# A change to a kernel

A Trainium2 kernel in Tile. Each change is traced through the code before it is run; then its result is given, and at the end why.

## The inputs

From the reference program:

~~~python
D_MODEL = 1024
BATCH = 1
SEQ = 512
DEPTH = 1
CHUNK = 64
N_META = 16
PAD_FRONT = CHUNK - N_META
SSD_EXPAND = 2
SSD_INNER = SSD_EXPAND * D_MODEL
SSD_HEAD_DIM = 64
SSD_HEADS = SSD_INNER // SSD_HEAD_DIM
SSD_GROUPS = 8
SSD_HPG = SSD_HEADS // SSD_GROUPS
SSD_STATE = 128
SSD_CONV = 4
SSD_GN = SSD_GROUPS * SSD_STATE
SSD_XBC = SSD_INNER + 2 * SSD_GN
POOL_WIDTH = D_MODEL
POOL_WINDOWS = (2, 4, 8, 16)
POOL_GROUPS = len(POOL_WINDOWS)
POOL_GROUP_DIM = POOL_WIDTH // POOL_GROUPS
N_BRANCH = 2
COL_Z = 0
COL_XBC = COL_Z + SSD_INNER
COL_DT = COL_XBC + SSD_XBC
COL_POOL = COL_DT + SSD_HEADS
COL_GATE = COL_POOL + POOL_WIDTH
IN_COLS = COL_GATE + N_BRANCH * D_MODEL
N_EXPERTS = 16
N_EXPERT_GROUPS = 4
EXPERTS_PER_GROUP = N_EXPERTS // N_EXPERT_GROUPS
TOP_K = 2
D_EXPERT = 512
DN_ALPHA = (2.0 * DEPTH) ** 0.25
DN_BETA = (8.0 * DEPTH) ** -0.25
LN_EPS = 1e-5
RMS_EPS = 1e-5
kernel_name = "hybrid_ssd_pool_moe_deepnorm"
~~~

The reference program's inputs, by name, type and shape:

~~~text
x: float32 [1, 512, 1024]
meta_tokens: float32 [16, 1024]
ln_in_g: float32 [1024]
ln_in_b: float32 [1024]
w_router: float32 [1024, 16]
w_in: float32 [1, 1024, 9248]
conv_w: float32 [1, 4, 4096]
conv_b: float32 [1, 4096]
dt_bias: float32 [1, 32]
a_log: float32 [1, 32]
d_skip: float32 [1, 32]
ssd_norm_w: float32 [1, 2048]
w_ssd_out: float32 [1, 2048, 1024]
w_pool: float32 [1, 4, 256, 256]
pool_scale: float32 [1, 1024]
b_gate: float32 [1, 2048]
w_out: float32 [1, 1024, 1024]
ln1_g: float32 [1, 1024]
ln1_b: float32 [1, 1024]
w_exp_gate: float32 [1, 16, 1024, 512]
w_exp_up: float32 [1, 16, 1024, 512]
w_exp_down: float32 [1, 16, 512, 1024]
ln2_g: float32 [1, 1024]
ln2_b: float32 [1, 1024]
~~~

## The kernel

This version passes the check below. Parts that the changes do not touch are left out, as marked.

~~~python
import itertools
import math
from contextlib import ExitStack
import concourse.bass as bass
import concourse.tile as tile
from concourse import mybir
from concourse._compat import with_exitstack
from concourse.masks import make_identity
F32 = mybir.dt.float32
F32R = mybir.dt.float32r
BF = mybir.dt.bfloat16
I32 = mybir.dt.int32
U32 = mybir.dt.uint32
AF = mybir.ActivationFunctionType
OP = mybir.AluOpType
AX = mybir.AxisListType
ENG = mybir.EngineType
D = 1024
NM = 16
S = 512
# ... lines 21 to 27 left out
COL_X = INNER
# ... lines 29 to 33 left out
NE = 16
# ... lines 35 to 39 left out
NT = S // 128
NX = 10
CAP = 96
# ... lines 43 to 73 left out
class InOrder:
    def __init__(self, tc, eng):
        self.tc, self.eng = tc, eng
    def __getattr__(self, name):
        f = getattr(self.eng, name)
        return lambda *a, **k: self.tc.keep_in_program_order(f(*a, **k))
@with_exitstack
def hybrid_kernel(ctx, tc, x, meta_tokens, ln_in_g, ln_in_b, w_router, w_in, conv_w, conv_b,
# ... lines 82 to 84 left out
    V, A, G, T, Q = nc.vector, nc.scalar, nc.gpsimd, nc.tensor, nc.sync
# ... lines 86 to 92 left out
    consts = ctx.enter_context(tc.tile_pool(name="consts", bufs=1))
    dram = ctx.enter_context(tc.tile_pool(name="dram", bufs=1, space=bass.MemoryType.DRAM))
# ... lines 95 to 100 left out
    h1_dram = dram.tile([S, D], F32, name="h1_dram")
    s_dram = dram.tile([4, 128, 2, S], F32, name="s_dram")
    o_dram = dram.tile([S, D], F32, name="o_dram")
# ... lines 104 to 107 left out
    G.affine_select(out=mask, in_=mask, pattern=[[1, 128]], compare_op=OP.is_ge, fill=0.0,
                    base=0, channel_multiplier=-1)
# ... lines 110 to 114 left out
    G.affine_select(out=tri, in_=onesb, pattern=[[1, 128]], compare_op=OP.is_ge, fill=0.0,
                    base=-1, channel_multiplier=-1)
    exact = dict(allow_small_or_imprecise_dtypes=True)
    iota_r = consts.tile([128, 128], F32, name="iota_r")
    G.iota(iota_r, pattern=[[1, 128]], base=0, channel_multiplier=0, **exact)
    tokc = consts.tile([128, NT], F32, name="tokc")
    G.iota(tokc, pattern=[[128, NT]], base=-FAR, channel_multiplier=1, **exact)
    tokf = consts.tile([128, NT], F32, name="tokf")
    G.iota(tokf, pattern=[[128, NT]], base=0, channel_multiplier=1, **exact)
    rev4 = consts.tile([128, 4], F32, name="rev4")
    G.iota(rev4, pattern=[[-1, 4]], base=4, channel_multiplier=0, **exact)
# ... lines 126 to 139 left out
    wsl = consts.tile([128, NE], F32, name="wsl")
    ixq = [consts.tile([128, NE], I32, name=f"ixq{i}") for i in range(2)]
    wq = [consts.tile([128, NE], F32, name=f"wq{i}") for i in range(2)]
    rest = consts.tile([128, NT], I32, name="rest")
# ... lines 144 to 154 left out
    def rsqrt_steps(r, u, hv, src, scale, eps):
        yield V.tensor_scalar(hv, src, 0.5 * scale, 0.5 * eps, op0=OP.mult, op1=OP.add)
        yield V.tensor_scalar(r.bitcast(I32), hv.bitcast(I32), -0.5, SEED, op0=OP.mult, op1=OP.add)
        for _ in range(3):
# ... lines 159 to 163 left out
            if r.shape[1] == 1:
                yield V.tensor_scalar(r, u, -1.5, r, op0=OP.add, op1=OP.mult)
            else:
                yield V.scalar_tensor_tensor(r, u, -1.5, r, op0=OP.add, op1=OP.mult)
    def run(steps):
        for _ in steps:
            pass
    def weave(*steps):
        steps = list(steps)
        while steps:
            steps = [s_ for s_ in steps if next(s_, None) is not None]
    def ln_stats(pool, v, rows=128, e=LN_EPS):
        st = pool.tile([128, 2, 6], F32, name="st", tag="st", bufs=2)
        for i in range(2):
            V.bn_stats(st[:rows, i, :], v[:rows, i * 512:(i + 1) * 512])
        return ln_scale(pool, st, rows, e)
    def ln_scale(pool, st, rows=128, e=LN_EPS, between=None):
        mv = pool.tile([128, 8], F32, name="mv", tag="mv", bufs=2)
        mean, var, r, u, nb, hv = (mv[:rows, i:i + 1] for i in range(6))
        V.bn_aggr(mv[:rows, 0:2], st[:rows])
# ... lines 184 to 199 left out
    def halves(shape):
        nsp[0] += 1
        return [wsp.tile(list(shape), F32R, name=n, tag=n + "3" if o and nsp[0] % 3 == 0 else n,
                         bufs=1 if o and nsp[0] % 3 == 0 else 2) for n, o in zip(("wh", "wl"), third)]
    def split(src, n=1, E=None, copies=None):
        wh, wl = halves(src.shape)
        split_to(wh, wl, src, n, E, copies)
        return wh, wl
    def split_to(wh, wl, src, n=1, E=None, copies=None):
        m = src.shape[1] // n
        for i in range(n):
            c = slice(i * m, (i + 1) * m)
            if copies is None:
                A.copy(wh[:, c], src[:, c])
            elif i == 0:
                A.copy(wh, src)
            (E[i] if E else V).tensor_sub(wl[:, c], src[:, c], wh[:, c])
# ... lines 217 to 220 left out
    def gather(dst, src, ix):
        n = ix.shape[0]
        return G.indirect_dma_start(out=dst[:n], out_offset=None, in_=src, in_offset=off(ix), **lim(src))
    with ExitStack() as p1:
        hH = hpool.tile([128, KT, L], F32R, name="hH")
        hL = [hpool.tile([128, n, L], F32R, name=f"hL{u}") for u, n in enumerate((4, 2, 2))]
        hH, hL = [hH[:, k, :] for k in range(KT)], [t[:, k, :] for t, n in zip(hL, (4, 2, 2)) for k in range(n)]
# ... lines 228 to 234 left out
        for i in range(NPRE):
            t = grp.tile([128, L + 3], F32, name=f"pre{i}", bufs=1)
            G.memset(t[:, 0:3], 0.0)
            pre.append(t)
# ... lines 239 to 249 left out
        def proj(ps, wh, wl, j=0):
            n = 0
            cs = slice(j * 128, (j + 1) * 128)
            for k in range(KT):
                for w, h in ((wh, hH), (wh, hL), (wl, hH)):
# ... lines 255 to 258 left out
        def proj_half(ps, wh, wl, j, i):
            cs = slice(j * 128, (j + 1) * 128)
            n = 0
            for k in range(KT):
                for w, h in ((wh, hH), (wh, hL), (wl, hH)):
# ... lines 264 to 266 left out
        def proj512(ps, wh, wl, j=0):
            n = 0
            cs = slice(j * 128, (j + 1) * 128)
            for k in range(KT):
                for w, h in ((wh, hH), (wh, hL), (wl, hH)):
# ... lines 272 to 275 left out
        def conv(ps, ct, o):
            p = pre[npre[0] % NPRE]
            npre[0] += 1
            A.copy(p[:, 3:].rearrange("p (i c) -> p i c", i=2), ps[:, :, :HF])
            V.tensor_scalar(o, p[:, 0:L], cwc[:, ct:ct + 1], None, op0=OP.mult)
            for k in range(1, 4):
                V.scalar_tensor_tensor(o, p[:, k:k + L], cwc[:, 32 * k + ct:32 * k + ct + 1], o,
                                       op0=OP.mult, op1=OP.add)
            A.activation(o, o, AF.Silu, bias=col(C_CB + ct))
            return o
        st, yst, yend = {}, {}, {}
        def g_x(g):
            MARK(f"x{g}")
            wh, wl = split(load_win(COL_X + g * 256, 256))
            xs = pair("x")
            for j in range(2):
                ps = mm()
                proj(ps, wh, wl, j)
                conv(ps, 2 * g + j, xs[:, j, :])
            st[g] = [[xs[:, j, :] for j in range(2)]]
        def g_bc(g):
# ... lines 297 to 301 left out
            wh, wl = split(r)
            bc = pair("bc")
            for i in range(2):
                ps = mm()
                proj(ps, wh, wl, i)
                conv(ps, 16 + 8 * i + g, bc[:, i, :])
                st[g].append(bc[:, i, :])
        def g_z(g):
            MARK(f"z{g}")
            wh, wl = split(load_win(g * 256, 256))
            if g + 1 == GROUPS and ZS:
                for j in range(2):
                    ps = ss()
                    proj512(ps, wh, wl, j)
                    A.activation(st[g][3][1][:, j, :], ps, AF.Silu)
                return
            ps = mm()
            for j in range(2):
                proj512(ps[:, j, :], wh, wl, j)
            A.activation(st[g][3][1][:, :2, :], ps, AF.Silu)
# ... lines 322 to 339 left out
        def rows(v, r0, n):
            Q.dma_start(packA[r0:r0 + n, :], flat(v).rearrange("(t p) -> t p", p=128))
        rows(conv_b, C_CB, 32)
        rows(pool_scale, C_PS, 8)
        rows(b_gate, C_BG, 16)
        rows(ssd_norm_w, C_NW, 16)
        rows(ln1_g, C_G1, 8)
        rows(ln1_b, C_B1, 8)
# ... lines 348 to 355 left out
        def evac_h(dst, src, k, n):
            f = hbig("hf", HFB)[:, :n]
            h = hH[k][:, dst:dst + n]
            if k % 4 < EV[0]:
                A.activation(f, src, AF.Identity, bias=col(C_B + k), scale=col(C_G + k))
            else:
                V.tensor_scalar(f, src, col(C_G + k), col(C_B + k), op0=OP.mult, op1=OP.add)
            last_[A] = A.copy(h, f).ins
            E = G if k % 4 < EV[1] else V
            last_[E] = E.tensor_sub(hL[k][:, dst:dst + n], f, h).ins
# ... lines 366 to 370 left out
        def stats(v, n, o):
            s_ = hd.tile([128, 2, 6], F32, name="st", tag="st", bufs=3)
            for h in range(2):
                V.bn_stats(s_[:n, h, :], v[:n, h * 512:(h + 1) * 512])
            V.bn_aggr(o[:n], s_[:n])
        def chain(i, scale):
            yield from rsqrt_steps(rq[i][:, 0], rq[i][:, 1], rq[i][:, 2], ab[i][:, :, 1], scale, LN_EPS)
# ... lines 378 to 381 left out
        V, A, G = (InOrder(tc, e_) for e_ in plain)
        wdr = rawp.tile([128, KT, 4, HEADS], F32, name="raw", tag="raw")
        A.copy(wdr, wdt[:, :, None, :].to_broadcast([128, KT, 4, HEADS]))
        wdt_ = split(wdr.rearrange("p k r c -> p k (r c)"), 1, [G])
        stats(xm, NM, ab[0][:, 2, :])
        stats(xt[0], 128, ab[0][:, 0, :])
        stats(xt[1], 128, ab[0][:, 1, :])
# ... lines 389 to 395 left out
        for t in (2, 3):
# ... lines 397 to 400 left out
            A.activation(nm, nm, AF.Copy, scale=-1.0 / D)
            A.activation(jk, xt[t], AF.Square, bias=nm, accum_out=a_[:, 1:2])
        pd, pp0 = mm(), mm()
        wp0_ = halves((128, KT, 256))
        def split_p0(i):
            c = slice(2 * i, 2 * i + 2)
            A.copy(wp0_[0][:, c], wp0[:, c])
# ... lines 408 to 424 left out
        for t in (2, 3):
            nm, r, nb = sums_[:, t - 2:t - 1], rq[1][:, 0, t - 2:t - 1], rq[1][:, 3, t - 2:t - 1]
            if t == 2:
                V.tensor_mul(nb, nm, r)
                A.activation(xt[t], xt[t], AF.Identity, bias=nb, scale=r)
            else:
                V.tensor_scalar(xt[t], xt[t], nm, r, op0=OP.add, op1=OP.mult)
# ... lines 432 to 438 left out
        V, A, G = plain
# ... lines 440 to 449 left out
        for ins in last_.values():
            after_head.enter_context(tc.issue_after(ins))
# ... lines 452 to 458 left out
        dv, gt = hbig("hf", HFB), hbig("hf", HFB)
        A.activation(dv.rearrange("p (i c) -> p i c", i=2), pd[:, :, :HF], AF.Identity, bias=col(C_DT))
        V.scalar_tensor_tensor(de, dv, -1.0, dv, op0=OP.mult, op1=OP.min)
        A.activation(de, de, AF.Exp)
        V.tensor_scalar(du, de, 1.0, None, op0=OP.add)
        V.tensor_scalar(dd, du, -1.0, None, op0=OP.add)
        A.activation(du, du, AF.Ln)
        V.tensor_mul(du, du, de)
        V.tensor_scalar(dq, dd, 0.0, None, op0=OP.is_equal)
# ... lines 468 to 472 left out
        V.scalar_tensor_tensor(dv, dv, 0.0, du, op0=OP.max, op1=OP.add)
# ... lines 474 to 476 left out
        V.tensor_scalar(de, dv, acol, None, op0=OP.mult)
        chunks = [(0, NM)] + [(NM + 128 * c, 128) for c in range(NT)]
        for c0, n in chunks:
            V.tensor_tensor_scan(du[:, c0:c0 + n], ones[:, :n], de[:, c0:c0 + n], 0.0,
                                 op0=OP.mult, op1=OP.add)
        A.activation(dd, du, AF.Exp)
        for c0, n in chunks:
            A.activation(dq[:, c0:c0 + n], du[:, c0:c0 + n], AF.Exp, scale=-1.0,
                         bias=du[:, c0 + n - 1:c0 + n])
# ... lines 486 to 509 left out
        def gate(c0, b0, sg):
            MARK("gate")
            wh, wl = split(load_win(c0, 256))
            ps = mm()
            for j in range(2):
                proj512(ps[:, j, :], wh, wl, j)
            for j in range(2):
                last_[A] = A.activation(sg[j], ps[:, j, :], AF.Sigmoid, bias=col(b0 + j)).ins
        def g_pool(gi):
# ... lines 519 to 522 left out
            wh, wl = split(r) if gi else wp0_
# ... lines 524 to 526 left out
            for j in range(2):
                if gi or j:
                    ps = mm()
                    proj(ps, wh, wl, j)
# ... lines 531 to 533 left out
                A.copy(p.rearrange("p (i c) -> p i c", i=2), ps[:, :, :HF])
# ... lines 535 to 541 left out
                A.copy(mH[:, j, :], o)
# ... lines 543 to 546 left out
            wh, wl = split(rp)
            for d in range(2):
                ps = ss()
                n = 0
                for j in range(2):
                    for w_, m in ((wh, mH), (wh, mL), (wl, mH)):
                        T.matmul(ps, lhsT=w_[:, j, d * 128:(d + 1) * 128], rhs=m[:, j, :],
                                 start=(n == 0), stop=(n == 5))
                        n += 1
                last_[V] = V.scalar_tensor_tensor(pooled[gi // 2][:, 2 * (gi % 2) + d, :], ps,
                                                  col(C_PS + 2 * gi + d), sg[d], op0=OP.mult, op1=OP.mult).ins
        after_head = ExitStack()
        for ins in last_.values():
            after_head.enter_context(tc.issue_after(ins))
# ... lines 561 to 574 left out
        for i, w in enumerate((wrg, wr[:, 1])):
            V.tensor_reduce(out=wsb[:, i, :], in_=w.rearrange("p k e -> p e k"), op=OP.add, axis=AX.X)
# ... lines 577 to 579 left out
        ck = [slice(NM + c * 128, NM + (c + 1) * 128) for c in range(NT)]
        def heads(v, n=4):
            return v.rearrange("p (h c) -> p h c", h=n)
        def ssd_a(g):
            MARK(f"ssda{g}")
            xs, Bt, Ct = st[g][:3]
# ... lines 586 to 610 left out
            A.copy(Bk, pb)
# ... lines 612 to 616 left out
            A.copy(Bm, pm[:NM, 0:128])
# ... lines 618 to 647 left out
            A.copy(prev[:, 0, :], p[:, 0, :])
# ... lines 649 to 652 left out
            st[g].append((M, ze, X, prev))
        def ssd_b(g):
            MARK(f"ssdb{g}")
            xs, Bt, Ct, (M, ze, X, prev) = st.pop(g)
            zs, ea = ze[:, :2, :], ze[:, 2:, :]
            ys = []
            for j in range(2):
                dg = ss()
                of = ss()
                for c in range(NT):
                    T.matmul(of[:, c * 128:(c + 1) * 128], lhsT=prev[:, c, j * 128:(j + 1) * 128],
# ... lines 664 to 670 left out
                V.tensor_mul(y, of, ea[:, j, :])
                V.scalar_tensor_tensor(y, xs[j][:, NM:], col(C_DS + 2 * g + j), y,
                                       op0=OP.mult, op1=OP.add)
                V.tensor_add(y, y, dg)
                V.tensor_mul(y, y, zs[:, j, :])
                ys.append(y)
# ... lines 677 to 679 left out
            for j in range(2):
                A.activation(sq[j], ys[j], AF.Square)
                nw = col(C_NW + 2 * g + j)
                ends = [A.activation(yH[:, j, :], ys[j], AF.Copy, scale=nw).ins,
                        V.scalar_tensor_tensor(yL[:, j, :], ys[j], nw, yH[:, j, :],
                                               op0=OP.mult, op1=OP.subtract).ins]
            ends.append(V.tensor_add(sq[0], sq[0], sq[1]).ins)
# ... lines 687 to 695 left out
        def g_out(g, wgt=None, ts=range(NT), ps2=()):
            MARK(f"out{g}")
            yH, yL, rstd = yst[g]
            wh, wl = wgt or out_w(g)
            for t, hf in [(t, hf) for t in ts for hf in range(2)]:
                if t in ps2 and hf == 0:
                    p2 = mm()
                ps = p2[:, hf, :] if t in ps2 else ss()
                n = 0
                for j in range(2):
                    for w, y in ((wh, yH), (wl, yH), (wh, yL)):
                        T.matmul(ps, lhsT=y[:, j, t * 128:(t + 1) * 128],
                                 rhs=w[:, j, hf * 512:(hf + 1) * 512], start=(n == 0), stop=(n == 5))
                        n += 1
                a = acc[t][:, hf * 512:(hf + 1) * 512]
                if (t, hf) in POOLED.get(g, ()):
                    f = pre[npre[0] % NPRE][:, :512]
                    npre[0] += 1
                    A.activation(f, ps, AF.Copy, scale=rstd[:, t:t + 1])
# ... lines 715 to 717 left out
                else:
                    last_[V] = V.scalar_tensor_tensor(a, ps, rstd[:, t:t + 1], a, op0=OP.mult, op1=OP.add).ins
# ... lines 720 to 746 left out
        for q in range(4):
            sg = gate_pair(q)
            A.dma_start(sg, s_dram[q])
            sg0.append(sg)
# ... lines 751 to 754 left out
        def wo_half(hf):
            for u in range(2):
                r = rawp.tile([128, 4, 512], F32, name="raw", tag="raw")
                Q.dma_start(r, w_out[0, u * 512:(u + 1) * 512, hf * 512:(hf + 1) * 512]
                            .rearrange("(j p) c -> p j c", p=128))
                if hf:
                    with ExitStack() as late:
                        for ins in yend[GROUPS - 1]:
                            late.enter_context(tc.issue_after(ins))
                        wo[hf].append(wcols(split(r)))
                else:
                    if u:
                        w0 = hpool.tile([128, 4, 512], F32R, name="wo", tag="hL0")
                        w1 = [hpool.tile([128, 2, 512], F32R, name="wo", tag=f"hL{i}") for i in (1, 2)]
                        for i in range(2):
                            c = slice(2 * i, 2 * i + 2)
                            split_to(w0[:, c], w1[i], r[:, c], E=[G])
                        wo[hf].append(wcols([w0]) + [[t[:, k, :] for t in w1 for k in range(2)]])
                    else:
# ... lines 774 to 776 left out
                        wo[hf].append(wcols(w))
        wo_half(0)
        mixT = []
        def mix(t):
            MARK(f"mix{t}")
            c = slice(t * 128, (t + 1) * 128)
            mt = ga.tile([128, 2, KT, 128], F32R, name="mt", tag=("ze", "XP", "yHL", "M")[t])
            mixT.append(mt)
            for i in range(2):
                k4 = slice(4 * i, 4 * i + 4)
# ... lines 787 to 793 left out
                last_[A] = A.copy(mt[:, 0, k4], m).ins
                (G if (t, i) in MS else V).tensor_sub(mt[:, 1, k4], m, mt[:, 0, k4])
        def out_mm(t, hf, stages=None, at=()):
            pso = (ss() if PX == 2 else mm()[:, PX, :]) if (t, hf) == (0, 0) else psC.tile([128, 512], F32, name="pso")
            ops = [(k, w, i) for k in range(KT) for w, i in ((0, 0), (1, 0), (0, 1))]
            for n, (k, w, i) in enumerate(ops):
                for r in [r for m, r in at if m == n]:
                    next(stages[r])
                MARK(f"wo{t}{hf}")
                T.matmul(pso, lhsT=mixT[t][:, i, k, :], rhs=wo[hf][k // 4][w][k % 4],
# ... lines 804 to 816 left out
        lnp = p1.enter_context(tc.tile_pool(name="lnp", bufs=2, reuse_waits="tile"))
        vt = [lnp.tile([128, D], F32, name=f"v{t}", bufs=1) for t in range(NT)]
# ... lines 819 to 822 left out
        wg, wu, wd = w_exp_gate[0], w_exp_up[0], w_exp_down[0]
        order = [g * 4 + k for k in range(4) for g in range(4)]
# ... lines 825 to 829 left out
        with tc.high_priority():
            G_ = InOrder(tc, G)
            for t in range(NT):
                G_.dma_start(vt[t], h_dram[t * 128:(t + 1) * 128, :])
            rows2(G_, first, wu[order[0]], 512)
            G_.dma_start(g1B, bcast_row(ln1_g, D))
            last_[G] = G_.dma_start(b1B, bcast_row(ln1_b, D)).ins
# ... lines 837 to 846 left out
        for r, src, r0 in ((wg_[1], wg[order[0]], 512), (wg_[0], wg[order[0]], 0), (wu_[0], wu[order[0]], 0)):
# ... lines 848 to 852 left out
        def post(t, hf, pso):
            c = slice(hf * 512, (hf + 1) * 512)
            V.scalar_tensor_tensor(vt[t][:, c], vt[t][:, c], ALPHA, pso, op0=OP.mult, op1=OP.add)
            V.bn_stats(sta[t][:, hf, :], vt[t][:, c])
        def rmax(o, i):
            V.tensor_reduce(out=o, in_=i, op=OP.max, axis=AX.X)
        def router(t):
            MARK(f"router{t}")
            v = vt[t]
            hT = lnp.tile([128, KT, 128], F32, name="hT", bufs=1)
            for i in range(2):
# ... lines 864 to 866 left out
                A.copy(hT[:, 4 * i:4 * i + 4, :], p)
# ... lines 868 to 872 left out
            with tc.high_priority(offset=HP1) if t == NT - 1 else ExitStack():
# ... lines 874 to 880 left out
                ex = A.activation(e8, lg.rearrange("p (g e) -> p g e", g=4)[:, :, None, :].to_broadcast([128, 4, 2, 4]),
                             AF.Exp, scale=-1.0, bias=mn)
                exs.append(ex.ins)
                with tc.issue_after(ex.ins):
                    A.activation(v, v, AF.Identity, bias=nb, scale=r)
                if t < NT - 1:
                    G.dma_start(h1_dram[t * 128:(t + 1) * 128, :], h1)
                else:
                    with tc.issue_after(ex.ins):
                        A.dma_start(h1_dram[t * 128:(t + 1) * 128, :], h1)
                e4 = e8[:, :, 0, :]
                ef = e8.rearrange("p g c e -> p g (c e)")
                pr6 = small("pr6", 24).rearrange("p (g e) -> p g e", g=4)
                V.tensor_add(pr6[:, :, 0:4], ef[:, :, 0:4], ef[:, :, 1:5])
                V.tensor_add(pr6[:, :, 4:6], ef[:, :, 0:2], ef[:, :, 2:4])
                gs, gm, gq, gx = small("gs", 4), small("gm"), small("gq", 4), small("gx")
                rmax(gs, pr6)
                rmax(gm, pr6.rearrange("p g e -> p (g e)"))
                V.scalar_tensor_tensor(gq, gs, gm, rev4, op0=OP.is_equal, op1=OP.mult)
                rmax(gx, gq)
                ms = small("ms", NE)
                V.scalar_tensor_tensor(ms.rearrange("p (g e) -> p g e", g=4),
                                       rev4[:, :, None].to_broadcast([128, 4, 4]), gx, e4,
                                       op0=OP.is_equal, op1=OP.mult)
                m8, i8, fi = small("m8", 8), small("i8", 8, U32), small("fi", 2)
                V.max(out=m8, in_=ms)
                V.max_index(out=i8, in_max=m8, in_values=ms)
                V.tensor_copy(fi, i8[:, 0:2])
                oh = [oha[:, t, k, :] for k in range(2)]
                V.tensor_scalar(oh[0], iota_r[:, :NE], fi[:, 0:1], None, op0=OP.is_equal)
                V.scalar_tensor_tensor(ohs[:, t, :], iota_r[:, :NE], fi[:, 1:2], oh[0],
                                       op0=OP.is_equal, op1=OP.add)
# ... lines 913 to 919 stand in the diff
            yield
            MARK(f"router{t}")
            pr = ss()
            for q in range(t):
                T.matmul(pr[:, :NE], lhsT=onesb, rhs=ohs[:, q, :], start=(q == 0), stop=False)
            T.matmul(pr[:, :NE], lhsT=tri, rhs=ohs[:, t, :], start=(t == 0), stop=True)
            R0 = xg1[:, t * 128:(t + 1) * 128]
            e0 = slice(order[0], order[0] + 1)
            with tc.high_priority():
                r0_ins.append(V.scalar_tensor_tensor(R0, iota_r, pr[:, e0], ohs[:, t, e0].to_broadcast([128, 128]),
                                                     op0=OP.is_equal, op1=OP.mult).ins)
            R0s.append(R0)
            yield
            MARK(f"router{t}")
            with tc.high_priority(offset=HP2) if t >= NT - 2 else ExitStack():
                jk = small("jk", 2 * NE)
                den = small("den")
                V.tensor_add(den, m8[:, 0:1], m8[:, 1:2])
                V.reciprocal(den, den)
                V.tensor_scalar(wts[:, t, :], m8[:, 0:2], den, 1.0 / ALPHA, op0=OP.mult, op1=OP.mult)
                for k in range(2):
                    to = small(f"to{k}", 2 * NE)
                    A.activation(to[:, :NE], oh[k], AF.Copy, scale=tokc[:, t:t + 1])
                    A.activation(to[:, NE:], oh[k], AF.Copy, scale=wts[:, t, k:k + 1])
# ... lines 944 to 946 left out
                    R = lnp.tile([128, 128], F32, name="R", tag=f"R{k}", bufs=1)
# ... lines 948 to 950 left out
        def x_out(ps, n):
            for k in range(KT):
                o, p = xT[:, k, :n], ps[k // 4][:, k % 4, :n]
                g, b = (gb1[:, i, k:k + 1] for i in range(2))
                if k < 4:
                    A.activation(o, p, AF.Identity, bias=b, scale=g)
                else:
                    last_[V] = V.tensor_scalar(o, p, g, b, op0=OP.mult, op1=OP.add).ins
        def place(t):
# ... lines 960 to 962 left out
            for k in range(KT):
                T.matmul(xps[k // 4][:, k % 4, :CAP], lhsT=cols2(vt[t], k), rhs=R0s[t][:, :CAP],
                         start=(t == 0 and k % 4 == 0), stop=(t == NT - 1 and k % 4 == 3))
        def quad(p, lhs, rhs, m, **kw):
            for j in range(4):
                last_['PE'] = T.matmul(p[BK * j:BK * (j + 1), m], lhsT=lhs(j), rhs=rhs(j), **kw).ins
        def gu(ws, ps=None):
# ... lines 970 to 972 left out
            for n in range(KT):
                w, k = ws[n // 4], n % 4
                quad(ps, lambda j: xT[:, n, BK * (j // 2):BK * (j // 2) + BK],
                     lambda j: w[:, k, 256 * (j % 2):256 * (j % 2) + 256], slice(0, 256),
                     start=(n == 0), stop=(n == KT - 1))
            return ps
        def xprep(xg, n=CAP, new=None):
            MARK("xprep")
            ps = []
            for i in range(2):
                ps.append(new((128, 4, 128)) if new else psT.tile([128, 4, 128], F32, name="pt"))
# ... lines 984 to 993 left out
        def gu_third(i, ws, p=None):
            p = gu3 if p is None else p
            with third_block(i):
                for q, w2 in enumerate(ws):
                    for n in range(KT):
                        w, k = w2[n // 4], n % 4
                        quad(p, lambda j: xT[:, n, 2 * BK:3 * BK], lambda j: w[:, k, 128 * j:128 * j + 128],
                             slice(128 * q, 128 * q + 128), start=(n == 0), stop=(n == KT - 1))
# ... lines 1002 to 1019 left out
        T_, T = T, InOrder(tc, T)
        for hf in range(2):
            for t in range(1 - hf, NT):
                post(t, hf, out_mm(t, hf, stages, AT[t] if hf else ()))
# ... lines 1024 to 1028 left out
        with tc.high_priority():
            x_out(xps, CAP)
        pg0 = gu(wg_, psC.tile([128, 512], F32, name="pso")[:, :256])
        def to_idx(dst, src):
            return V.tensor_scalar(dst, src, float(FAR), None, op0=OP.add)
        MARK("idx")
        ix_ins = to_idx(idx, iw[:, :NE]).ins
        iws = small("iws", 2 * NE)
        V.tensor_copy(iws, iw)
        A.copy(wsl, iw[:, NE:])
        pq = ss()
        for i in range(2):
            sel = xg1[:, 512 + 128 * i:640 + 128 * i]
            T.matmul(pq[:, 2 * NE * i:2 * NE * (i + 1)], lhsT=sel, rhs=iws, start=True, stop=True)
            V.tensor_scalar(ixq[i], pq[:, 2 * NE * i:2 * NE * i + NE], 2.0 + 2.0 * i, few[:, 4 + i:5 + i],
                            op0=OP.mult, op1=OP.add)
            V.tensor_copy(wq[i], pq[:, 2 * NE * i + NE:2 * NE * (i + 1)])
        g1 = gather(xg1, h1_dram[:, :], idx[:CAP, order[1]:order[1] + 1]).ins
        pn = ss()
        for q in range(NT):
            T.matmul(pn[:, :NE], lhsT=onesb, rhs=ohs[:, q, :], start=(q == 0), stop=(q == NT - 1))
        ov = hpool.tile([128, NT * 96], F32, name="ov", tag="t96")
        cnt = ov[:, :NE]
        V.tensor_copy(cnt, pn[:, :NE])
        c1 = V.tensor_copy(ctab, cnt[0:1]).ins
        h0 = act(pg0, gu(wu_, psC.tile([128, 512], F32, name="pso")[:, :256]),
                 p3=gu_third(0, (wg_, wu_), ss()[:, :256]), sg=silu(pg0, sg=lnp.tile([128, KT * 128], F32, name="sg", tag="hT", bufs=1)))
        xprep(xg1, new=ss)
        T = T_
        with tc.issue_after(c1), tc.issue_after(g1), tc.issue_after(last_[V]):
            V_ = InOrder(tc, V)
# ... lines 1060 to 1066 stand in the diff
    psT = ctx.enter_context(tc.tile_pool(name="psT", bufs=3, space=bass.MemoryType.PSUM, reuse_waits="tile"))
    psY = ctx.enter_context(tc.tile_pool(name="psY", bufs=1, space=bass.MemoryType.PSUM, reuse_waits="tile"))
    nu = [0]
    def hb_(i):
        return lambda shape, dt: hb[:, i, :].rearrange("p (k c) -> p k c", c=shape[2])
    def tile_of(pool, tag, **kw):
        return lambda shape, dt: pool.tile(list(shape), dt, name="raw", tag=tag, **kw)
    one, two = dict(bufs=1), dict(bufs=2)
    places = ([tile_of(wsp, "wl3", **one)] + [tile_of(rawp, "raw")] * RP
              + [tile_of(rawx[i], "raw") for i in range(RX - 2, -1, -1)]
              + [hb_(1)] + [tile_of(ga, t) for t in ("ze", "XP", "yHL", "M")]
              + [tile_of(wsp, t, **two) for t in ("wh", "wl")] * 2
              + [tile_of(hpool, "hL0"), tile_of(wsp, "wh3", **one), hb_(0), tile_of(rawx[RX - 1], "raw")])
    turn = places[:2] + [tile_of(rawz, "raw")] * RZ + places[2:]
    def slot(shape, dt=F32):
        nu[0] += 1
        return (places[nu[0] - 1] if nu[0] <= len(places) else turn[(nu[0] - 1 - len(places)) % len(turn)])(shape, dt)
    def fetch(src, n):
        rs = []
        for u in range(2):
            r = slot((128, n // 128, src.shape[1]))
            if n == 512:
                rows2(Q, r, src, u * n)
            else:
                Q.dma_start(r, src[u * n:(u + 1) * n, :].rearrange("(k p) c -> p k c", p=128))
            rs.append(r)
        return rs
    YS = [mo.tile([128, 768], F32, name=f"ys{i}", bufs=1) for i in range(2)]
    hT = mo.tile([128, 4, 128], F32, name="hT", bufs=1)
    XG = [mo.tile([128, D], F32, name="xg", bufs=1), xg1]
    G.memset(XG[0], 0.0)
    def scatter(dst, src, ix, **kw):
        n = ix.shape[0]
        return G.indirect_dma_start(out=dst, out_offset=off(ix), in_=src[:n], in_offset=None, **lim(dst), **kw)
# ... lines 1101 to 1103 left out
    def count(i):
        with tc.issue_after(last_['PE']):
            cnts[i] = nc.values_load(ctab[0:1, order[i]:order[i] + 1], engines=[ENG.PE], min_val=0, max_val=S)
    def gu_all(src):
        ws = fetch(src, 512)
# ... lines 1109 to 1112 left out
    def htr(h, n=3):
# ... lines 1114 to 1117 left out
        if n:
            A.copy(hT[:, :n], p[:, :n])
    def htr_split(h, hhl):
# ... lines 1121 to 1124 left out
        for k in range(3):
# ... lines 1126 to 1131 left out
            A.copy(h, v)
            V.tensor_sub(l, v, h)
    def down(i, ws):
        MARK("down")
        p = psY.tile([128, 512], F32, name="py")
        for n in range(4):
            u, k = n // 2, n % 2
            w = ws[u]
            quad(p, lambda j: hT[:, k, 2 * BK * (j // 2) + BK * u:2 * BK * (j // 2) + BK * u + BK],
                 lambda j: w[:, k, 512 * (j % 2):512 * (j % 2) + 512], slice(0, 512), start=(n == 0), stop=(n == 3))
        with third_block(i):
            for n in range(4):
                w, k = ws[n // 2], n % 2
                quad(py3, lambda j: hT[:, 2, BK * n:BK * n + BK], lambda j: w[:, k, 256 * j:256 * j + 256],
                     slice(0, 256), start=(n == 0), stop=(n == 3))
        return p
    def down_all(src):
        ws = fetch(src, 256)
        p = [psG.tile([128, 512], F32, name="pye", tag="gu") for _ in range(2)]
        for n in range(4):
            for hf in range(2):
                T.matmul(p[hf], lhsT=hT[:, n, :], rhs=ws[n // 2][:, n % 2, hf * 512:(hf + 1) * 512],
                         start=(n == 0), stop=(n == 3))
        return p
    def down_split(us, hhl):
        MARK("down")
        py = [psG.tile([128, 512], F32, name="pye", tag="gu")[:CAP] for _ in range(2)]
        for u in range(2):
            wh, wl = us[u]
            ms = [(k, n, hf) for k in range(2) for n in range(3) for hf in range(2)]
            if u == 1:
                ms.sort(key=lambda m: m[2])
            for k, n, hf in ms:
                x_, ww = ((0, wh), (0, wl), (1, wh))[n]
                T.matmul(py[hf], lhsT=hhl[:, x_, 2 * u + k, :], rhs=ww[:, k, hf * 512:(hf + 1) * 512],
                         start=(u == 0 and k == 0 and n == 0), stop=(u == 1 and k == 1 and n == 2))
        return py
    def fl(v):
        return v.rearrange("p a b -> p (a b)")
    def apart(ins, n):
        for o in [o for a in adds[-n:] for o in a]:
            tc.declare_no_dep(ins, o, reason="experts of different groups have no token in common")
        if len(adds) > n:
            for o in adds[-n - 1]:
                tc.add_manual_dep(ins, o.name,
                                  mybir.DependencyInfo(mybir.DependencyClass.Sync, mybir.DependencyReason.DATA),
                                  reason="the last expert of the group")
    def add_rows(p, i):
        ys = YS[i % 2]
        both = []
        for q, (c, n) in enumerate(((slice(0, 512), 2), (slice(512, 768), 4))):
            A.activation(ys[:, c], (p, py3)[q], AF.Copy, scale=col_of(wq[q], i))
            sc = scatter(o_dram[:, :].rearrange("s (h c) -> (s h) c", h=n), ys[:, c], col_of(ixq[q], i),
                         compute_op=OP.add).ins
            apart(sc, 3)
            both.append(sc)
        tc.declare_no_dep(both[1], both[0], reason="different tokens")
        adds.append(both)
        return both
    gb2 = []
    def ln2_cols():
        mv = mo.tile([128, 8], F32, name="mv", tag="mv", bufs=5)
        return [mv[:, i:i + 1] for i in range(8)], mv[:, 0:2]
    def scale_steps(c, st=None, shift=False):
        mean, var, _, r, u, nb, hv, _ = c
        if st is not None:
            yield V.bn_aggr(st[1], st[0])
        yield from rsqrt_steps(r, u, hv, var, 1.0 if st else 1.0 / D, EPS2)
        if shift and st:
            yield V.scalar_tensor_tensor(nb, mean, -1.0, r, op0=OP.mult, op1=OP.mult)
        elif shift:
            yield V.tensor_mul(nb, mean, r)
    def ln2_apply(v, o, mean, r, c=slice(0, D)):
        V.scalar_tensor_tensor(o[:, c], v[:, c], mean, gb2[0][:, c], op0=OP.subtract, op1=OP.mult)
        V.scalar_tensor_tensor(o[:, c], o[:, c], r, gb2[1][:, c], op0=OP.mult, op1=OP.add)
    def gather_o(og, ix, E):
        E.memset(og, 0.0)
        gather(og, o_dram[:, :], ix)
        return og
    def add_part(py, w_, og, on, st, hf):
        c = slice(hf * 512, (hf + 1) * 512)
        V.scalar_tensor_tensor(on[:, hf, :], py[hf], w_, og[:, c], op0=OP.mult, op1=OP.add)
        V.bn_stats(st[:, hf, :], on[:, hf, :])
    def finish_rows(py, w_, ix, og):
        on, st = spare[0], bn_tile()
        for hf in range(2):
            add_part(py, w_, og, on, st, hf)
        scatter(o_dram[:, :], fl(on), ix)
        c, ag = ln2_cols()
        weave(scale_steps(c, (st, ag)))
        ln2_apply(fl(on), og, c[0], c[3])
        scatter(out, og, ix)
    def bn_tile():
# ... lines 1225 to 1231 stand in the diff
        def stats(self, i):
            st = bn_tile()
            for hf in range(2):
                V.bn_stats(st[:, hf, :], self.rows[i][:, hf * 512:(hf + 1) * 512])
            V.bn_aggr(self.mv[:, i, :], st)
        def sums(self, i):
            mean, var, nm = self.mv[:, i, 0:1], self.mv[:, i, 1:2], self.rs[:, 3, i:i + 1]
            A.activation(self.junk, self.rows[i], AF.Copy, scale=1.0 / D, accum_out=mean)
            A.activation(nm, mean, AF.Copy, scale=-D ** -0.5)
            A.activation(self.junk, self.rows[i], AF.Square, bias=nm, scale=D ** -0.5, accum_out=var)
        def parts_of(self, c):
            return self.mv[:, c, 0], self.mv[:, c, 1], *(self.rs[:, k, c] for k in range(4))
        def scales(self, c):
            mean, var, r, u, hv, nb = self.parts_of(c)
            run(rsqrt_steps(r, u, hv, var, 1.0, EPS2))
            V.scalar_tensor_tensor(nb, mean, -1.0, r, op0=OP.mult, op1=OP.mult)
        def root(self, c):
            A.activation(self.rs[:, 0, c], self.mv[:, c, 1], AF.Sqrt, bias=epsc)
        def steps(self, c):
            mean, var, r, u, hv, nb = self.parts_of(c)
            V.tensor_scalar(hv, var, EPS2, -0.5, op0=OP.add, op1=OP.mult)
            V.reciprocal(r, r)
            V.tensor_mul(u, r, r)
            V.tensor_mul(u, u, hv)
            V.scalar_tensor_tensor(r, u, 1.5, r, op0=OP.add, op1=OP.mult)
            V.scalar_tensor_tensor(nb, mean, -1.0, r, op0=OP.mult, op1=OP.mult)
        def scaled(self, i):
            v = self.rows[i]
            A.activation(v, v, AF.Identity, bias=self.rs[:, 3, i:i + 1], scale=self.rs[:, 0, i:i + 1])
        def gain(self, i):
            V.tensor_mul(self.rows[i], self.rows[i], gb2[0])
        def store(self, i, ix):
            self.sts.append(scatter(out, self.rows[i], ix, compute_op=OP.add).ins)
            for o_ in self.sts[:-1]:
                tc.declare_no_dep(self.sts[-1], o_, reason="different rows")
    def overflow():
# ... lines 1268 to 1271 left out
        V.tensor_scalar(ntx, cnt, float(CAP), None, op0=OP.is_gt)
        for lim in range(CAP + 128, S, 128):
            V.scalar_tensor_tensor(ntx, cnt, float(lim), ntx, op0=OP.is_gt, op1=OP.add)
        V.tensor_tensor_scan(inc, ones[:, :NE], ntx, 0.0, op0=OP.mult, op1=OP.add)
# ... lines 1276 to 1280 left out
        V.scalar_tensor_tensor(sx, bk, 128.0, rank, op0=OP.mult, op1=OP.add)
        V.tensor_scalar(sx, sx, 1.0 - CAP, None, op0=OP.add)
        V.scalar_tensor_tensor(sx, rank, float(CAP), sx, op0=OP.is_ge, op1=OP.mult)
        V.tensor_scalar(sx, sx, -1.0, None, op0=OP.add)
        V.tensor_tensor(out=cmpt, in0=inc[0:1, None, :].to_broadcast([1, NX, NE]),
                        in1=iota_r[0:1, 0:NX, None].to_broadcast([1, NX, NE]), op=OP.is_le)
        V.tensor_reduce(out=efl[0:1, 1:1 + NX], in_=cmpt, op=OP.add, axis=AX.X)
        V.tensor_scalar(efl[0:1, 1:1 + NX], efl[0:1, 1:1 + NX], float(NE - 1), None, op0=OP.min)
        V.tensor_copy(efl[0:1, 0:1], inc[0:1, NE - 1:NE])
        V.tensor_copy(etab, efl[0:1, :])
    def col_of(v, i):
        return v[:, order[i]:order[i] + 1]
    def ix_of(i):
        return idx[:CAP, order[i]:order[i] + 1]
    adds = []
    plain = V, A, G, Q, T
    T = InOrder(tc, T)
    cnts = {}
    hs = {0: h0}
    last = NE - 1
    for i, e in list(enumerate(order))[1:last - 1]:
        gather(XG[(i + 1) % 2], h1_dram[:, :], ix_of(i + 1))
        wg2, wu2 = fetch(wg[e], 512), fetch(wu[e], 512)
        pg = gu(wg2)
        count(i)
        htr(hs.pop(i - 1))
        pu = gu(wu2)
        hs[i] = act(pg, pu, p3=gu_third(i, (wg2, wu2)))
        xprep(XG[(i + 1) % 2])
# ... lines 1310 to 1317 stand in the diff
    r = slot((128, 2, D))
    gb2 += [r[:, 0, :], r[:, 1, :]]
    Q.dma_start(gb2[0], bcast_row(ln2_g, D))
    fv = [slot((128, 2, D)) for _ in range(4)]
# ... lines 1322 to 1336 stand in the diff
    hhl = slot((128, 4, 512), F32R).rearrange("p a c -> p (a c)")[:, :768]
    hhl = hhl.rearrange("p (h k c) -> p h k c", h=2, k=4)
    spare = slot((128, 4, 512))
# ... lines 1340 to 1405 stand in the diff
    V.tensor_copy(ixl[:CAP], ix_of(last))
    with tc.issue_after(last_['SP']):
        nx = nc.values_load(etab[0:1, 0:1], min_val=0, max_val=NX)
    nu[0] = after
    with tc.For_i(0, nx, 1) as j:
        ex = nc.values_load(etab[0:1, bass.ds(j + 1, 1)], engines=[ENG.SP], min_val=0, max_val=NE - 1)
        scatter(o_dram[:, :], fl(on), ixl[:CAP])
        V.memset(ixl, FAR)
        sr = mo.tile([128, NT, 2], F32, name="sr", bufs=1)
        V.tensor_scalar(sr, sx, jc, None, op0=OP.subtract)
        V.tensor_scalar(jc, jc, 128.0, None, op0=OP.add)
        pi = psT.tile([128, 512], F32, name="pt")
        for t in range(NT):
            for k in range(2):
                R = fl(spare[0])[:, 128 * k:128 * k + 128]
                V.tensor_scalar(R, iota_r, sr[:, t, k:k + 1], None, op0=OP.is_equal)
                tw = mo.tile([128, 2], F32, name="twx")
                V.tensor_copy(tw[:, 0:1], tokc[:, t:t + 1])
                V.tensor_copy(tw[:, 1:2], wts[:, t, k:k + 1])
                T.matmul(pi[:, 0:2], lhsT=R, rhs=tw, start=(t == 0 and k == 0), stop=(t == NT - 1 and k == 1))
        ixx = mo.tile([128, 1], I32, name="ixx", bufs=1)
# ... lines 1427 to 1429 left out
        V.memset(XG[0], 0.0)
        gather(XG[0], h1_dram[:, :], ixx)
        ox = gather_o(slot((128, 2, D))[:, 0, :], ixx, V)
        xprep(XG[0], 128)
# ... lines 1434 to 1436 left out
        p = down_all(wd[e1].rearrange("o d f -> (o d) f"))
# ... lines 1438 to 1444 left out
def kernel(**inputs):
# ... lines 1446 to 1452 left out
    for name in _INS:
        a = _np.ascontiguousarray(inputs[name])
        arrays[f"in_{name}_dram"] = a
        args.append(nc.dram_tensor(f"in_{name}_dram", a.shape, _mybir.dt.from_np(a.dtype), kind="ExternalInput").ap())
    for i, (shape, dtype) in enumerate(_OUTS):
        dt = _mybir.dt.from_np(_np.dtype(dtype))
        args.append(nc.dram_tensor(f"out_{i}_dram", shape, dt, kind="ExternalOutput").ap())
# ... lines 1460 to 1463 left out
~~~

## The check

Each version is built for the chip and then run in the instruction-level simulator with its race detector on. The run must end, and the outputs must be finite and agree with the reference within bounds. A version can fail by a data race, a semaphore race, a deadlock, NaN or inf, wrong values, a read of memory that it has not written, or a refusal by the build. The simulator fills memory that was never written with NaN and refuses most reads of bytes that still belong to an earlier tile. Tile gives a tile its slot at its first write; tiles of one tag take their slots in the order in which the code first writes them, while other ready work may be reordered; a deadlock over slots is found when the kernel is built. The race detector takes semaphore waits and drains, with what follows from them, as order. Queue order serves between TensorE's matmuls and transposes, except in the row-tile case below; on another engine it does not order a compute instruction's write after an earlier compute instruction's read, whatever the distance. It also counts as data races, when nothing orders them, two engines on one PSUM bank and 32-partition quadrant, reads included; two matmuls from different row tiles of one tiling mode into one bank and quadrant; and two Pool instructions in which different Q7 cores both read or both write the same 16 partitions, the cores being counted from each operand's start partition. A wait on an engine's compute instruction covers its earlier compute instructions. Most reads of SBUF or PSUM bytes last written under another tensor's name are refused, padding included.

## Change 1, to the kernel above

~~~diff
--- before.py
+++ after.py
@@ -913,7 +913,7 @@
                 V.tensor_scalar(oh[1], iota_r[:, :NE], fi[:, 1:2], None, op0=OP.is_equal)
             with tc.high_priority(offset=-3000):
                 rf, r1 = tokf[:, t:t + 1], small("rf")
-                for e_ in order[-3:]:
+                for e_ in order[-4:]:
                     o_ = rest[:, t:t + 1] if e_ == order[-1] else r1
                     V.scalar_tensor_tensor(o_, ohs[:, t, e_:e_ + 1], float(FAR), rf, op0=OP.mult, op1=OP.add)
                     rf = o_
@@ -1060,7 +1060,7 @@
             for t in range(NT):
                 V_.tensor_mul(vt[t], vt[t], g1B)
                 V_.tensor_add(vt[t], vt[t], b1B)
-                G.dma_start(o_dram[t * 128:(t + 1) * 128, :], vt[t])
+                A.dma_start(o_dram[t * 128:(t + 1) * 128, :], vt[t])
     rawz = ctx.enter_context(tc.tile_pool(name="rawz", bufs=RZ, reuse_waits="tile"))
     mo = ctx.enter_context(tc.tile_pool(name="mo", bufs=2, reuse_waits="tile"))
     psG = ctx.enter_context(tc.tile_pool(name="psG", bufs=2, space=bass.MemoryType.PSUM, reuse_waits="tile"))
@@ -1225,7 +1225,7 @@
         return mo.tile([128, 2, 6], F32, name="st", tag="st", bufs=3)
     class Finish:
         def __init__(self, rows, junk):
-            self.rows, self.junk, self.n = rows, junk, len(rows)
+            self.rows, self.junk, self.n = rows, junk, len(rows) + 1
             self.mv = mo.tile([128, self.n, 2], F32, name="mvf", bufs=1)
             self.rs = mo.tile([128, 4, self.n], F32, name="rsf", bufs=1)
             self.sts = []
@@ -1310,8 +1310,10 @@
         if i == 1:
             with tc.issue_after(last_[V]):
                 overflow()
+        if i == last - 2:
+            break
         add_rows(down(i - 1, fetch(wd[order[i - 1]], 256)), i - 1)
-    i, e = last - 1, order[last - 1]
+    w2, e = fetch(wd[order[last - 3]], 256), order[last - 1]
     wg2, wu2, w3 = fetch(wg[e], 512), fetch(wu[e], 512), fetch(wd[order[last - 2]], 256)
     wg_, wp_ = fetch(wg[order[last]], 512), fetch(wd[e], 256)
     wu_, wd_ = fetch(wu[order[last]], 512), fetch(wd[order[last]], 256)
@@ -1322,15 +1324,32 @@
     fv = [v[:, k, :] for v in fv for k in range(2)]
     for t in range(NT):
         last_['SP'] = Q.dma_start(fv[t], o_dram[t * 128:(t + 1) * 128, :]).ins
-    rows3 = fv[NT:NT + 3]
-    for v in rows3:
+    rows4 = fv[NT:]
+    for v in rows4:
         G.memset(v, 0.0)
-    gather(XG[(i + 1) % 2], h1_dram[:, :], ix_of(i + 1))
+    gather(XG[last % 2], h1_dram[:, :], ix_of(last))
+    i = last - 1
+    V, A, G = (InOrder(tc, e_) for e_ in (V, A, G))
+    def rows_of(k, n):
+        ins = gather(rows4[k], o_dram[:, :], ix_of(last - 3 + k)).ins
+        apart(ins, n)
+        gets.append(ins)
+    def add_to(p, k):
+        for sc in add_rows(p, k):
+            for g_ in gets:
+                tc.declare_no_dep(sc, g_, reason="experts of different groups have no token in common")
+    gets = []
+    fin = Finish(fv[:NT] + rows4[:3], None)
+    add_to(down(i - 2, w2), i - 2)
+    rows_of(3, 1)
+    rows_of(0, 0)
+    for t in range(NT):
+        fin.stats(t)
+    fin.scales(slice(0, NT))
     pg = gu(wg2)
     count(i)
     htr(hs.pop(i - 1))
     pu = gu(wu2)
-    V, A, G = (InOrder(tc, e_) for e_ in (V, A, G))
     hs[i] = act(pg, pu, p3=gu_third(i, (wg2, wu2)))
     xprep(XG[(i + 1) % 2])
     us = [[slot((128, 2, D), F32R) for _ in range(2)] for _ in range(2)]
@@ -1340,66 +1359,58 @@
     spare = [spare[:, 2 * k:2 * k + 2] for k in range(2)]
     after = nu[0]
     on = spare[1]
+    fin.rows.append(fl(on))
+    fin.junk = fl(spare[0])
+    for t in range(NT):
+        fin.scaled(t)
+        fin.gain(t)
+    fin.store(0, rest[:, 0:1])
+    add_to(down(i - 1, w3), i - 1)
+    for t in range(1, NT):
+        fin.store(t, rest[:, t:t + 1])
     V.memset(fl(on)[CAP:], 0.0)
-    for w, (wh, wl) in zip(wd_, us):
-        A.copy(wh, w)
-        V.tensor_sub(wl, w, wh)
-    add_rows(down(i - 1, w3), i - 1)
-    def rows_of(k, ins, n):
-        ins.append(gather(rows3[k], o_dram[:, :], ix_of(last - 2 + k)).ins)
-        return ins[-1]
-    gets = []
-    apart(rows_of(2, gets, 2), 2)
-    rows_of(0, gets, 0)
-    fin = Finish(fv[:NT] + rows3[:2] + [fl(on)], fl(spare[0]))
-    tiles = slice(0, NT)
-    for t in range(NT):
-        fin.stats(t)
-    fin.scales(tiles)
+    def part(k):
+        A.copy(us[k][0], wd_[k])
+        V.tensor_sub(us[k][1], wd_[k], us[k][0])
+    part(0)
+    fin.stats(NT)
+    fin.scales(slice(NT, NT + 1))
     pg = gu(wg_)
     count(last)
     htr(hs.pop(i))
     sg = silu(pg)
-    for sc in add_rows(down(i, wp_), i):
-        for g_ in gets:
-            tc.declare_no_dep(sc, g_, reason="experts of different groups have no token in common")
-    for t in range(NT - 1):
-        fin.scaled(t)
-        fin.gain(t)
-    for t in range(2):
-        fin.store(t, rest[:, t:t + 1])
-    rows_of(1, gets, 0)
+    part(1)
+    add_to(down(i, wp_), i)
+    rows_of(1, 1)
+    fin.scaled(NT)
+    fin.gain(NT)
+    fin.store(NT, ix_of(last - 3))
+    rows_of(2, 0)
     act(None, gu(wu_), p3=gu_third(last, (wg_, wu_)), sg=sg)
     htr_split(sg, hhl)
     A.activation(epsq, epsc, AF.Sqrt)
     py = down_split(us, hhl)
-    fin.scaled(NT - 1)
-    fin.gain(NT - 1)
-    for t in range(2, NT):
-        fin.store(t, rest[:, t:t + 1])
-    fin.sums(NT)
-    fin.stats(NT + 1)
-    two, end = slice(NT, NT + 2), slice(NT + 2, NT + 3)
-    w_, og, st = col_of(wsl, last)[:CAP], rows3[2], bn_tile()
+    fin.sums(NT + 1)
+    fin.scales(slice(NT + 1, NT + 2))
+    fin.scaled(NT + 1)
+    fin.stats(NT + 2)
+    w_, og, st = col_of(wsl, last)[:CAP], rows4[3], bn_tile()
+    for hf in range(2):
+        V.scalar_tensor_tensor(on[:CAP, hf, :], py[hf], w_, og[:CAP, hf * 512:hf * 512 + 512], op0=OP.mult, op1=OP.add)
+        V.bn_stats(st[:, hf, :], on[:, hf, :])
+        if not hf:
+            fin.gain(NT + 1)
+            fin.store(NT + 1, ix_of(last - 2))
+    V.bn_aggr(fin.mv[:, NT + 3, :], st)
+    two = slice(NT + 2, NT + 4)
     fin.root(two)
-    V.scalar_tensor_tensor(on[:CAP, 0, :], py[0], w_, og[:CAP, 0:512], op0=OP.mult, op1=OP.add)
-    V.bn_stats(st[:, 0, :], on[:, 0, :])
     fin.steps(two)
-    V.scalar_tensor_tensor(on[:CAP, 1, :], py[1], w_, og[:CAP, 512:], op0=OP.mult, op1=OP.add)
-    V.bn_stats(st[:, 1, :], on[:, 1, :])
-    fin.scaled(NT)
-    V.bn_aggr(fin.mv[:, NT + 2, :], st)
-    fin.root(end)
-    fin.gain(NT)
-    fin.store(NT, ix_of(last - 2))
-    fin.steps(end)
-    fin.scaled(NT + 1)
-    fin.gain(NT + 1)
-    fin.store(NT + 1, ix_of(last - 1))
-    A.activation(og, fl(on), AF.Identity, bias=fin.rs[:, 3, NT + 2:NT + 3], scale=fin.rs[:, 0, NT + 2:NT + 3])
-    fin.rows[NT + 2] = og
-    fin.gain(NT + 2)
-    fin.store(NT + 2, ix_of(last))
+    A.activation(og, fl(on), AF.Identity, bias=fin.rs[:, 3, NT + 3:NT + 4], scale=fin.rs[:, 0, NT + 3:NT + 4])
+    fin.rows[NT + 3] = og
+    fin.scaled(NT + 2)
+    for n in (3, 2):
+        fin.gain(NT + n)
+        fin.store(NT + n, ix_of(last - 3 + n))
     V, A, G, Q, T = plain
     with tc.issue_after(last_['SP']):
         last_['SP'] = Q.dma_start(gb2[1], bcast_row(ln2_b, D)).ins
~~~

### Trace

1. Hunks in order.
- Hunk 1: the `rest` loop runs over `order[-4:]` instead of `order[-3:]`; touches `rest`, `r1`, `ohs`.
- Hunk 2: the store of `vt[t]` to `o_dram` moves from the GpSimd queue to the ScalarE queue.
- Hunk 3: `Finish.n` becomes `len(rows) + 1`; sizes `mvf`, `rsf`.
- Hunk 4: the loop breaks at `i == last - 2` before its `add_rows`; the `wd[order[12]]` fetch becomes `w2`.
- Hunk 5: `rows4 = fv[NT:]`; new `rows_of`, `add_to`; `fin` is built earlier; `InOrder` for V, A, G starts earlier.
- Hunk 6: the tail is reordered; four experts finish from gathered rows; touches `out`, `o_dram`, `YS`, `on`, `spare`, `us`, tag `st`.

2. Hunk 1. `order` is 0,4,8,12,1,5,9,13,2,6,10,14,3,7,11,15, so `order[-4:]` is 3, 7, 11, 15, one expert from each group. The router takes both experts from the one group picked by `gx`, so a token has at most one of these four and its index gains `FAR` at most once. Such tokens are skipped by the `rest` stores and, up to `CAP` per expert, covered by `ix_of(12..15)`. Outside the overflow loop, each token is stored at most once.

3. Hunk 2. The copy is fp32 to fp32 with no cast or accumulate, legal from ScalarE. Readers of `o_dram` depend on it as on any tracked write. `add_rows` for position 0 has empty `adds`, so `apart` drops nothing there. Positions 1 to 3 drop edges only to earlier scatters, not to this store. Closed.

4. Shapes. `fv` holds 8 rows, so `rows4` has 4, all memset. `Finish(fv[:4] + rows4[:3])` has 7 rows, n = 8, and `fl(on)` is appended as row 7. The highest indices are `mv[:, 7]` and `rs[:, k, 6:8]`, in range. `junk` is set before `fin.sums(5)`, its only user.

5. Loop and slots. The loop runs i = 1..13. Trip 1 adds position 0, trip 12 adds position 11, trip 13 breaks with `hs[12]` popped and transposed into `hT`. `w2` takes the same two slot numbers as before, so the ring numbering is unchanged. `down(12, w2)` is written before `htr(hs.pop(13))` overwrites `hT`, and `third_block(12)` needs `count(12)`, made on trip 12. Can holding `w2` longer close a slot cycle? After `w2` come 12 fetch slots, `r` and four `fv` slots: 17 before `down(12)`. `turn` has 15 + RP + RX + RZ entries; RP, RX and RZ are left out. `down(12)` needs only `w2`, `hT` from trip 13, `psY` and `py3`. `psY` was freed by the activations of position 11. The ScalarE instructions of `add_rows(12)` are first in the ScalarE chain, and the PE chain has `down(12)` ahead of every user of the later slots. A later fetch waiting for the `w2` slot therefore waits on something that does not wait on it.

6. `add_to(down(12), 12)`. `adds` has 12 entries. `apart(sc, 3)` drops positions 9, 10, 11 (experts 6, 10, 14; groups 1, 2, 3) and adds a Sync edge to position 8 (expert 2, group 0, the group of expert 3). `gets` is empty. The `fv[t]` loads were traced after adds 0..11 and before this one, so they read all twelve, and the write-after-read edge stays.

7. Gathers.
- `rows_of(3, 1)` reads expert 15's tokens. `adds` has 13 entries; it drops position 12 (group 0) and waits on `adds[-2]`, position 11 (expert 14, group 3), which is the last earlier writer of that group.
- `rows_of(0, 0)`: `adds[-0:]` is the whole list, so `declare_no_dep` runs against all 13 positions, including same-group 0, 4, 8. Then `len(adds) > 0` adds a Sync edge to `adds[-1]`, position 12, both scatters. Is that enough? Position 12 waited on 8, 8 on 4, 4 on 0, each through `apart(sc, 3)`. The check takes what follows from waits as order, so all group 0 writers are covered. Whether the builder keeps a manual edge on a pair just declared independent is not shown; the printed lines request the edge last, and the Trainium skill does not say.
- `rows_of(1, 1)` comes after `add_to(…, 14)`, with 15 entries. It drops position 14 (expert 11, group 2) and waits on position 13 (expert 7), whose tokens it reads.
- `rows_of(2, 0)` waits on `adds[-1]`, position 14, which chains to 10, 6, 2.

The Trainium skill, "DMA: Bandwidth & Descriptors", states that DMAs on one queue are not ordered and only the completion semaphore orders them; each edge above is `DependencyClass.Sync`.

8. Dropped edges in `add_to`. Position 13 (group 1) drops 10, 11, 12, waits on 9 (expert 6), and is freed from the gathers of experts 15 and 3. Position 14 (group 2) drops 11, 12, 13, waits on 10, and is freed from the same two gathers, since `rows_of(1, 1)` is traced later. All freed pairs are of different groups and share no token row. Do empty index lanes collide? `to_idx` adds `FAR`, so lanes of `idx` without a token point beyond the rows; the scatters' `ixq` adds columns of `few` instead, and these, `off` and `lim` are left out.

9. Values. A `rest` token has both experts in positions 0..11, complete in `fv[t]`; the old code needed position 12 before that load, the new one excludes those tokens. Expert 3, 7 and 11 tokens are gathered after their own add. Expert 15 tokens get `py * w_ + og` into `on[:CAP]`, with `on[CAP:]` memset first, so `bn_stats` reads 128 written partitions. Row mapping: `fin.store(4, ix_of(12))` uses `rows4[0]`, `store(5, ix_of(13))` `rows4[1]`, and n = 3, 2 give rows 7 and 6 with `ix_of(15)`, `ix_of(14)`, matching `rows4[3]` and `rows4[2]`. Each row passes stats or sums, scale, `scaled`, `gain`, `store` once: rows 0..3 by `scales(0:4)`, row 4 by `scales(4:5)`, row 5 by `sums` and `scales(5:6)`, rows 6 and 7 by `root` and `steps`. With a one-column slice `r.shape[1] == 1` selects the `tensor_scalar` form with a `[128,1]` pointer scalar, which is legal. `gb2[0]` is loaded before the first `gain`.

10. In-order chains. VectorE begins with stats of `fv[0..3]`, which wait only on the loads; the `act` of position 14 follows and waits on PE work that needs nothing later in that chain. On GpSimd, `fin.store(0)` waits on `gain(0)`, traced earlier; every Sync edge points to an earlier scatter. `part(0)` writes `us[0]` after `down(13, w3)`; the old code wrote both `us` pairs before that `down`, so the first writes moved later against the releases of `w3` and `wp_`. First writes of `on`, `us`, `hhl` keep their relative order. Tag `st` has 3 buffers, each released by its own `bn_aggr`. `YS[0]` is reused at 14 after the scatters of 12, a tracked edge.

11. The stores into `out` accumulate; the line that first writes `out` is left out, and the new stores are traced after the same earlier code. Growth is one column in `mvf` and `rsf`.

12. Weighing. No step led to a fault. The riskiest new access is the gather `rows_of(0, 0)`, which drops every edge to earlier scatters; it is closed by `tc.add_manual_dep(ins, o.name, …Sync…)` on `adds[-1]` and the chain 12, 8, 4, 0. A slot deadlock under the unseen ring sizes ranks second and found no cycle. The version is expected to pass.

Verdict before the run: it passes the check (chance of passing: 77 in 100).

### Result

The version failed with a data race.

~~~text
RaceCondition: Single-core race (core 0)
READ(o_dram_72) without proper synchronization with prior op WRITE(o_dram_72) that updates DMASW5_49 to 96, but this READ only waited on DMASW5_49 >= 80. Both are SDMA packets (numbered per (queue, engine) ring, over the whole run, in the order their producers registered them): prior is packet #45 on SWDGE queue 0 (qPoolDynamic) engine 1; current is packet #50 on SWDGE queue 0 (qPoolDynamic) engine 0: different SDMA engines of one queue, and nothing but a waited semaphore orders packets across engines. Remedy: wait the earlier DMA's semaphore before issuing the later one, or keep every packet  [cut]
Prior Instruction I-9078 :  PL DMACopy wait:S[Activation_49]>=423 out=[dt.float32@o_dram_72_set:[[512, 1024], [1, 512]]] in=[dt.float32@ys0_6573_set:[[768, 128], [1, 512]], dt.int32@ixq0_113_set+10:[[16, 128], [1, 1]], R[Pool_val_1023_9076]] queue=qPoolDynamic mode=Copy oob_is_err=False cce_op=AluOpType.add single_packet=False ant_dge_precooked=False  update:S[DMASW5_49]+=16
Current Instruction I-9970 :  PL DMACopy wait:S[Pool_49]>=77 out=[dt.float32@raw_9523_set:[[2048, 96], [1, 1024]]] in=[dt.float32@o_dram_72_set:[[1024, 512], [1, 1024]], dt.int32@idx_111_set+11:[[16, 96], [1, 1]], R[Pool_val_511_9968]] queue=qPoolDynamic mode=Copy oob_is_err=False cce_op=AluOpType.bypass single_packet=False ant_dge_precooked=False  update:S[DMASW2_49]+=16
~~~

## Trying a fix

The READ I-9970 gathers `o_dram` through `idx` column 11: expert 11, position 14, so it is `rows_of(2, 0)`. The prior WRITE I-9078 uses `ys0` and `ixq0` column 10: expert 10, position 10, the same group 2. It raises DMASW5_49 to 96; the READ waited only for 80. In `apart`, `adds[-n:]` with n = 0 is `adds[0:]`, so all fifteen positions are declared independent, position 14 included. The manual edge then asks for that same pair; the missing order shows that it likely does not survive. Hunk 5's `apart(ins, n)` set this off; the old calls with 0 skipped `apart`. `rows_of(0, 0)` has the same slip. An empty selection for n = 0 in `apart` cures both calls and retains the edge to `adds[-1]`. The remedy text is cut.

~~~diff
--- before.py
+++ after.py
@@ -1170,5 +1170,5 @@
         return v.rearrange("p a b -> p (a b)")
     def apart(ins, n):
-        for o in [o for a in adds[-n:] for o in a]:
+        for o in [o for a in (adds[-n:] if n else []) for o in a]:
             tc.declare_no_dep(ins, o, reason="experts of different groups have no token in common")
         if len(adds) > n:
~~~

For n = 0 nothing is declared independent, so tracked edges remain and the Sync edge covers both scatters of `adds[-1]`. Position 14 waits on 10 and position 12 on 8, so the same-group writers are ordered. Calls with n = 1 or 3 are unchanged, and no space is added. The gathers may now start later; their edges point backward, so a cycle is unlikely. A race or slot deadlock in the reordered tail that the first fault hid remains the main risk. Chance of passing: 77 in 100.

The patched version passed the check.

The pass confirms that `declare_no_dep` over the whole list caused the failure; the patched version was not run on a chip. The patch cures the fault: both n = 0 gathers are again ordered after every earlier same-group scatter-add. It gives up the overlap of these two gathers with earlier experts of other groups. That the manual edge was lost remains likely, since no run tested it alone, and the twin `rows_of(0, 0)` was not tested alone either.

## Why change 1 failed

The shared queue does not order a DMA's read after an earlier DMA's write of the same bytes; a waited completion semaphore does, as the Trainium skill, "DMA: Bandwidth & Descriptors", states; the message says the same of packets on different engines. The kernel before the change called `apart` with 3 and 2, where the dropped and the awaited positions are disjoint, and its `rows_of` ignored n. On a chip the gather could read rows before an expert's add has landed.

The trace in hindsight. Step 7 saw that "`adds[-0:]` is the whole list" and that the fate of a manual edge on a pair just declared independent "is not shown", yet it went on as if the edge survived: "`rows_of(2, 0)` waits on `adds[-1]`, position 14, which chains to 10, 6, 2." Step 12 called the twin gather "closed" by the same kind of edge. Step 9 built on this: "Expert 3, 7 and 11 tokens are gathered after their own add" was not assured for experts 3 and 11.

The printed code showed the warning: n = 0 is the only value for which both loops of `apart` name the same pair, and the old `rows_of(0, gets, 0)` never reached `apart`.

Step 5 miscounted without effect: seven fetches follow `w2`, so 14 slots and 19 in all, not 12 and 17; `turn` has 13 + RP + RX + RZ entries, not 15 +.

To carry over. When a change passes a new value, above all 0, to a helper that drops dependencies over `list[-n:]`, list the pairs dropped and the pairs re-added. Do not count on an edge to order a read of rows that an earlier DMA writes when the same pair is also declared independent.
